# Cross-attention start and MoE routing tail: reordered step timeline, with the last two FFN norms split into statistics and a later scaling step

A Trainium2 kernel in raw Bass, reviewed for correctness before it was run.

## The reference

~~~python
import math
import jax, jax.numpy as jnp
from jax import lax
import numpy as np
D_MODEL = 1024
BATCH = 1
SEQ = 512
DEPTH = 1
DEC_BATCH = 1
DEC_SEQ = 512
PAST_LEN = 128
GRID_W = 64
EPS = 1e-6
SSD_HEAD_DIM = 64
D_INNER = D_MODEL // 2
SSD_HEADS = D_INNER // SSD_HEAD_DIM
SSD_GROUPS = 2
SSD_STATE = 64
SSD_CHUNK = 128
CONV_W = 4
CONV_LEFT = (CONV_W - 1) // 2
CONV_CH = D_INNER + 2 * SSD_GROUPS * SSD_STATE
DT_MIN = 0.001
DT_MAX = 0.1
NA_HEADS = 4
NA_HEAD_DIM = D_MODEL // 16
NA_WIDTH = NA_HEADS * NA_HEAD_DIM
NA_MAX_KH = 8
NA_KW = 16
POOL_WINDOWS = (2, 4, 8, 16)
POOL_GROUPS = 4
POOL_WIDTH = D_MODEL - D_INNER - NA_WIDTH
POOL_GROUP_DIM = POOL_WIDTH // POOL_GROUPS
D_MIX = D_INNER + NA_WIDTH + POOL_WIDTH
D_IN = D_INNER + CONV_CH + 2 * SSD_HEADS + 3 * NA_WIDTH + POOL_WIDTH
SPLIT_POINTS = (D_INNER, D_INNER + CONV_CH, D_INNER + CONV_CH + 2 * SSD_HEADS, D_INNER + CONV_CH + 2 * SSD_HEADS + NA_WIDTH, D_INNER + CONV_CH + 2 * SSD_HEADS + 2 * NA_WIDTH, D_INNER + CONV_CH + 2 * SSD_HEADS + 3 * NA_WIDTH)
N_MEM = 256
XA_HEADS = 4
XA_HEAD_DIM = D_MODEL // 8
XA_WIDTH = XA_HEADS * XA_HEAD_DIM
N_EXPERT_GROUPS = 4
EXPERTS_PER_GROUP = 8
N_EXPERTS = N_EXPERT_GROUPS * EXPERTS_PER_GROUP
TOP_K = 2
D_EXPERT = D_MODEL // 4
MOE_BLOCK = 128
kernel_name = 'hybrid_ssd_natten_pool_hmoe_encoder'
def rms_norm(x, g):
    xf = x.astype(jnp.float32)
    y = xf * lax.rsqrt(jnp.mean(xf * xf, axis=-1, keepdims=True) + EPS)
    return (y * g.astype(jnp.float32)).astype(x.dtype)
def centred_depthwise_conv(u, w, b):
    T = u.shape[1]
    up = jnp.pad(u, ((0, 0), (CONV_LEFT, CONV_W - 1 - CONV_LEFT), (0, 0)))
    out = b
    for j in range(CONV_W):
        out = out + up[:, j:j + T] * w[j]
    return out
def ssd_chunked_scan(xh, dt, a, bm, cm):
    b, T, H, P = xh.shape
    G, N = bm.shape[2], bm.shape[3]
    R = H // G
    L = SSD_CHUNK
    nc = T // L
    la = (dt * a).reshape(b, nc, L, G, R)
    xdt = (xh.astype(jnp.float32) * dt[..., None]).reshape(b, nc, L, G, R, P)
    bc = bm.astype(jnp.float32).reshape(b, nc, L, G, N)
    cc = cm.astype(jnp.float32).reshape(b, nc, L, G, N)
    cs = jnp.cumsum(la, axis=2)
    tri = jnp.tril(jnp.ones((L, L), dtype=bool))
    seg = cs[:, :, :, None] - cs[:, :, None, :]
    decay = jnp.exp(jnp.where(tri[None, None, :, :, None, None], seg, -jnp.inf))
    cb = jnp.einsum('bclgn,bcsgn->bclsg', cc, bc)
    y_diag = jnp.einsum('bclsg,bclsgr,bcsgrp->bclgrp', cb, decay, xdt)
    decay_end = jnp.exp(cs[:, :, -1:] - cs)
    states = jnp.einsum('bclgn,bclgr,bclgrp->bcgrpn', bc, decay_end, xdt)
    chunk_decay = jnp.exp(cs[:, :, -1])
    def step(s, inp):
        st, dec = inp
        return s * dec[..., None, None] + st, s
    init = jnp.zeros((b, G, R, P, N), jnp.float32)
    _, s_in = lax.scan(step, init, (jnp.moveaxis(states, 1, 0), jnp.moveaxis(chunk_decay, 1, 0)))
    s_in = jnp.moveaxis(s_in, 0, 1)
    y_off = jnp.einsum('bclgn,bcgrpn,bclgr->bclgrp', cc, s_in, jnp.exp(cs))
    return (y_diag + y_off).reshape(b, T, H, P)
def ssd_heads(z, xbc_raw, dt_raw, conv_w, conv_b, dt_bias, a_log, d_skip, ssd_norm):
    b, T, _ = z.shape
    gn = SSD_GROUPS * SSD_STATE
    xbc = jax.nn.silu(centred_depthwise_conv(xbc_raw, conv_w, conv_b))
    xs = xbc[..., :D_INNER].reshape(b, T, SSD_HEADS, SSD_HEAD_DIM)
    bm = xbc[..., D_INNER:D_INNER + gn].reshape(b, T, SSD_GROUPS, SSD_STATE)
    cm = xbc[..., D_INNER + gn:].reshape(b, T, SSD_GROUPS, SSD_STATE)
    dtf = dt_raw.astype(jnp.float32)
    dt_fwd = jax.nn.softplus(dtf[..., :SSD_HEADS] + dt_bias[0].astype(jnp.float32))
    dt_bwd = jax.nn.softplus(dtf[..., SSD_HEADS:] + dt_bias[1].astype(jnp.float32))
    a_fwd = -jnp.exp(a_log[0].astype(jnp.float32))
    a_bwd = -jnp.exp(a_log[1].astype(jnp.float32))
    rev = lambda u: jnp.flip(u, axis=1)
    y_f = ssd_chunked_scan(xs, dt_fwd, a_fwd, bm, cm)
    y_b = rev(ssd_chunked_scan(rev(xs), rev(dt_bwd), a_bwd, rev(bm), rev(cm)))
    y = y_f + y_b + d_skip.astype(jnp.float32)[:, None] * xs.astype(jnp.float32)
    y = y.reshape(b, T, D_INNER) * jax.nn.silu(z.astype(jnp.float32))
    y = y.reshape(b, T, SSD_GROUPS, D_INNER // SSD_GROUPS)
    y = y * lax.rsqrt(jnp.mean(y * y, axis=-1, keepdims=True) + EPS)
    return (y.reshape(b, T, D_INNER) * ssd_norm.astype(jnp.float32)).astype(z.dtype)
def neighbourhood_attention(q, k, v, q_norm, k_norm, rpb):
    b, T, _ = q.shape
    R = T // GRID_W
    KH = min(NA_MAX_KH, R)
    heads = lambda u: u.reshape(b, R, GRID_W, NA_HEADS, NA_HEAD_DIM)
    qh = rms_norm(heads(q), q_norm)
    kh = rms_norm(heads(k), k_norm)
    vh = heads(v)
    rows = jnp.arange(R)
    row_start = jnp.clip(rows - NA_MAX_KH // 2, 0, R - KH)
    row_idx = row_start[:, None] + jnp.arange(KH)[None, :]
    k_g = kh[:, row_idx]
    v_g = vh[:, row_idx]
    s = jnp.einsum('brqhd,brikhd->bhrqik', qh, k_g).astype(jnp.float32) * (NA_HEAD_DIM ** -0.5)
    cols = jnp.arange(GRID_W)
    col_start = jnp.clip(cols - NA_KW // 2, 0, GRID_W - NA_KW)
    col_mask = (cols[None, :] >= col_start[:, None]) & (cols[None, :] < col_start[:, None] + NA_KW)
    dr = row_idx - rows[:, None] + (NA_MAX_KH - 1)
    dc = jnp.clip(cols[None, :] - cols[:, None] + (NA_KW - 1), 0, 2 * NA_KW - 2)
    bias = rpb.astype(jnp.float32)[:, dr[:, None, :, None], dc[None, :, None, :]]
    s = jnp.where(col_mask[:, None, :], s + bias[None], -jnp.inf)
    p = jax.nn.softmax(s, axis=(-2, -1))
    o = jnp.einsum('bhrqik,brikhd->brqhd', p.astype(v.dtype), v_g)
    return o.reshape(b, T, NA_WIDTH)
def multiscale_pool(u, pool_w, pool_scale):
    b, T, _ = u.shape
    uf = u.astype(jnp.float32).reshape(b, T, POOL_GROUPS, POOL_GROUP_DIM)
    csum = jnp.concatenate([jnp.zeros((b, 1, POOL_GROUPS, POOL_GROUP_DIM), jnp.float32), jnp.cumsum(uf, axis=1)], axis=1)
    t = jnp.arange(T)
    outs = []
    for gi, w in enumerate(POOL_WINDOWS):
        lo = jnp.clip(t - w // 2, 0, T)
        hi = jnp.clip(t + w // 2, 0, T)
        win_sum = csum[:, hi, gi] - csum[:, lo, gi]
        outs.append(win_sum / (hi - lo).astype(jnp.float32)[None, :, None] - uf[:, :, gi])
    d = jnp.stack(outs, axis=2)
    y = jnp.einsum('btgc,gcd->btgd', d, pool_w.astype(jnp.float32)).reshape(b, T, POOL_WIDTH)
    return (y * pool_scale.astype(jnp.float32)).astype(u.dtype)
def memory_cross_attention(hn, memn, w_xq, w_xkv, xq_norm, xk_norm, w_xo):
    b, T, _ = hn.shape
    M = memn.shape[1]
    q = rms_norm((hn @ w_xq).reshape(b, T, XA_HEADS, XA_HEAD_DIM), xq_norm)
    kv = (memn @ w_xkv).reshape(b, M, 2, XA_HEADS, XA_HEAD_DIM)
    k = rms_norm(kv[:, :, 0], xk_norm)
    v = kv[:, :, 1]
    s = jnp.einsum('bthd,bmhd->bhtm', q, k).astype(jnp.float32) * (XA_HEAD_DIM ** -0.5)
    p = jax.nn.softmax(s, axis=-1)
    o = jnp.einsum('bhtm,bmhd->bthd', p.astype(v.dtype), v).reshape(b, T, XA_WIDTH)
    return o @ w_xo
def hier_moe(hn, w_router_group, b_router_group, w_router_expert, b_router_expert, w_e_gate, w_e_up, w_e_down):
    b, T, D = hn.shape
    N = b * T
    A = N * TOP_K
    xt = hn.reshape(N, D)
    g_logits = (xt @ w_router_group).astype(jnp.float32) + b_router_group.astype(jnp.float32)
    g_sel = jnp.argmax(g_logits, axis=-1)
    g_gate = jnp.max(jax.nn.softmax(g_logits, axis=-1), axis=-1, keepdims=True)
    e_logits = ((xt @ w_router_expert).astype(jnp.float32) + b_router_expert.astype(jnp.float32)).reshape(N, N_EXPERT_GROUPS, EXPERTS_PER_GROUP)
    e_in = e_logits[jnp.arange(N), g_sel]
    top_val, top_loc = lax.top_k(e_in, TOP_K)
    gates = jax.nn.softmax(top_val, axis=-1) * g_gate
    e_id = (g_sel[:, None] * EXPERTS_PER_GROUP + top_loc).astype(jnp.int32)
    flat_e = e_id.reshape(A)
    flat_tok = jnp.repeat(jnp.arange(N, dtype=jnp.int32), TOP_K)
    flat_w = gates.reshape(A)
    order = jnp.argsort(flat_e)
    se, stok, sw = flat_e[order], flat_tok[order], flat_w[order]
    sizes = jnp.bincount(flat_e, length=N_EXPERTS)
    start = jnp.cumsum(sizes) - sizes
    psizes = (sizes + MOE_BLOCK - 1) // MOE_BLOCK * MOE_BLOCK
    pend = jnp.cumsum(psizes)
    pstart = pend - psizes
    dest = pstart[se] + (jnp.arange(A) - start[se])
    nb = (A + N_EXPERTS * (MOE_BLOCK - 1) + MOE_BLOCK - 1) // MOE_BLOCK
    P = nb * MOE_BLOCK
    tok_buf = jnp.full((P,), N, jnp.int32).at[dest].set(stok)
    w_buf = jnp.zeros((P,), jnp.float32).at[dest].set(sw)
    blk_expert = jnp.clip(jnp.searchsorted(pend, jnp.arange(nb) * MOE_BLOCK, side='right'), 0, N_EXPERTS - 1)
    x_pad = jnp.concatenate([xt, jnp.zeros((1, D), xt.dtype)], axis=0)
    def expert_block(args):
        idx, wts, e = args
        xb = x_pad[idx]
        hb = jax.nn.silu(xb @ w_e_gate[e]) * (xb @ w_e_up[e])
        return (hb @ w_e_down[e]).astype(jnp.float32) * wts[:, None]
    yb = lax.map(expert_block, (tok_buf.reshape(nb, MOE_BLOCK), w_buf.reshape(nb, MOE_BLOCK), blk_expert))
    out = jnp.zeros((N + 1, D), jnp.float32).at[tok_buf].add(yb.reshape(P, D))[:N]
    return out.reshape(b, T, D).astype(hn.dtype)
def encoder_layer(x, mem, norm_mix, w_in, conv_w, conv_b, dt_bias, a_log, d_skip, ssd_norm, na_q_norm, na_k_norm, na_rpb, pool_w, pool_scale, w_out, norm_xa, norm_mem, w_xq, w_xkv, xq_norm, xk_norm, w_xo, norm_ffn, w_router_group, b_router_group, w_router_expert, b_router_expert, w_e_gate, w_e_up, w_e_down):
    h = rms_norm(x, norm_mix)
    proj = h @ w_in
    z, xbc, dt_raw, q, k, v, u = jnp.split(proj, SPLIT_POINTS, axis=-1)
    y_ssd = ssd_heads(z, xbc, dt_raw, conv_w, conv_b, dt_bias, a_log, d_skip, ssd_norm)
    y_na = neighbourhood_attention(q, k, v, na_q_norm, na_k_norm, na_rpb)
    y_pool = multiscale_pool(u, pool_w, pool_scale)
    mix = jnp.concatenate([y_ssd, y_na.astype(x.dtype), y_pool], axis=-1) @ w_out
    x = x + mix.astype(x.dtype)
    x = x + memory_cross_attention(rms_norm(x, norm_xa), rms_norm(mem, norm_mem), w_xq, w_xkv, xq_norm, xk_norm, w_xo).astype(x.dtype)
    x = x + hier_moe(rms_norm(x, norm_ffn), w_router_group, b_router_group, w_router_expert, b_router_expert, w_e_gate, w_e_up, w_e_down)
    return x
def setup_inputs(seed: int = 0) -> dict:
    key = jax.random.key(seed)
    ks = jax.random.split(key, 40)
    f32 = jnp.float32
    def nrm(k, shape, scale):
        return jax.random.normal(k, shape, f32) * scale
    def gain(k, shape):
        return 1.0 + nrm(k, shape, 0.02)
    dt0 = jnp.exp(jax.random.uniform(ks[8], (DEPTH, 2, SSD_HEADS), f32, math.log(DT_MIN), math.log(DT_MAX)))
    dt_bias = dt0 + jnp.log(-jnp.expm1(-dt0))
    a_log = jnp.log(jax.random.uniform(ks[9], (DEPTH, 2, SSD_HEADS), f32, 1.0, 16.0))
    return {
        'x_prompt': nrm(ks[0], (BATCH, SEQ, D_MODEL), 1.0),
        'x_sample': nrm(ks[1], (DEC_BATCH, DEC_SEQ, D_MODEL), 1.0),
        'mem_prompt': nrm(ks[2], (BATCH, N_MEM, D_MODEL), 1.0),
        'mem_sample': nrm(ks[3], (DEC_BATCH, N_MEM, D_MODEL), 1.0),
        'norm_mix': gain(ks[4], (DEPTH, D_MODEL)),
        'w_in': nrm(ks[5], (DEPTH, D_MODEL, D_IN), D_MODEL ** -0.5),
        'conv_w': nrm(ks[6], (DEPTH, CONV_W, CONV_CH), CONV_W ** -0.5),
        'conv_b': nrm(ks[7], (DEPTH, CONV_CH), 0.02),
        'dt_bias': dt_bias,
        'a_log': a_log,
        'd_skip': 1.0 + nrm(ks[10], (DEPTH, SSD_HEADS), 0.1),
        'ssd_norm': gain(ks[11], (DEPTH, D_INNER)),
        'na_q_norm': gain(ks[12], (DEPTH, NA_HEAD_DIM)),
        'na_k_norm': gain(ks[13], (DEPTH, NA_HEAD_DIM)),
        'na_rpb': nrm(ks[14], (DEPTH, NA_HEADS, 2 * NA_MAX_KH - 1, 2 * NA_KW - 1), 0.1),
        'pool_w': nrm(ks[15], (DEPTH, POOL_GROUPS, POOL_GROUP_DIM, POOL_GROUP_DIM), POOL_GROUP_DIM ** -0.5),
        'pool_scale': gain(ks[16], (DEPTH, POOL_WIDTH)),
        'w_out': nrm(ks[17], (DEPTH, D_MIX, D_MODEL), D_MIX ** -0.5),
        'norm_xa': gain(ks[18], (DEPTH, D_MODEL)),
        'norm_mem': gain(ks[19], (DEPTH, D_MODEL)),
        'w_xq': nrm(ks[20], (DEPTH, D_MODEL, XA_WIDTH), D_MODEL ** -0.5),
        'w_xkv': nrm(ks[21], (DEPTH, D_MODEL, 2 * XA_WIDTH), D_MODEL ** -0.5),
        'xq_norm': gain(ks[22], (DEPTH, XA_HEAD_DIM)),
        'xk_norm': gain(ks[23], (DEPTH, XA_HEAD_DIM)),
        'w_xo': nrm(ks[24], (DEPTH, XA_WIDTH, D_MODEL), XA_WIDTH ** -0.5),
        'norm_ffn': gain(ks[25], (DEPTH, D_MODEL)),
        'w_router_group': nrm(ks[26], (DEPTH, D_MODEL, N_EXPERT_GROUPS), D_MODEL ** -0.5),
        'b_router_group': nrm(ks[27], (DEPTH, N_EXPERT_GROUPS), 0.01),
        'w_router_expert': nrm(ks[28], (DEPTH, D_MODEL, N_EXPERTS), D_MODEL ** -0.5),
        'b_router_expert': nrm(ks[29], (DEPTH, N_EXPERTS), 0.01),
        'w_e_gate': nrm(ks[30], (DEPTH, N_EXPERTS, D_MODEL, D_EXPERT), D_MODEL ** -0.5),
        'w_e_up': nrm(ks[31], (DEPTH, N_EXPERTS, D_MODEL, D_EXPERT), D_MODEL ** -0.5),
        'w_e_down': nrm(ks[32], (DEPTH, N_EXPERTS, D_EXPERT, D_MODEL), D_EXPERT ** -0.5),
    }
def reference(x_prompt, x_sample, mem_prompt, mem_sample, norm_mix, w_in, conv_w, conv_b, dt_bias, a_log, d_skip, ssd_norm, na_q_norm, na_k_norm, na_rpb, pool_w, pool_scale, w_out, norm_xa, norm_mem, w_xq, w_xkv, xq_norm, xk_norm, w_xo, norm_ffn, w_router_group, b_router_group, w_router_expert, b_router_expert, w_e_gate, w_e_up, w_e_down):
    layer_params = (norm_mix, w_in, conv_w, conv_b, dt_bias, a_log, d_skip, ssd_norm, na_q_norm, na_k_norm, na_rpb, pool_w, pool_scale, w_out, norm_xa, norm_mem, w_xq, w_xkv, xq_norm, xk_norm, w_xo, norm_ffn, w_router_group, b_router_group, w_router_expert, b_router_expert, w_e_gate, w_e_up, w_e_down)
    def trunk(x, mem):
        for layer in range(DEPTH):
            x = encoder_layer(x, mem, *[p[layer] for p in layer_params])
        return x
    y_prompt = trunk(x_prompt, mem_prompt)
    y_sample = trunk(x_sample, mem_sample)
    return (y_prompt, y_sample)
_drawn_inputs = setup_inputs
def setup_inputs(seed=0):
    import zlib
    import numpy as np
    out = dict(_drawn_inputs(seed))
    spreads = {}
    factors = {'ssd_norm': 2.807,
     'na_q_norm': 8.0,
     'na_k_norm': 8.0,
     'na_rpb': 4.14,
     'pool_scale': 3.572,
     'norm_xa': 8.0,
     'norm_mem': 5.915,
     'xq_norm': 8.0,
     'xk_norm': 8.0,
     'b_router_group': 34.576,
     'b_router_expert': 36.168,
     'norm_ffn': 8.0}
    for name, (base, spread) in spreads.items():
        noise = np.random.default_rng([zlib.crc32(name.encode()), seed]).standard_normal(out[name].shape)
        drawn = base * np.exp(spread * noise) if base else spread * noise
        out[name] = __import__('jax').numpy.asarray(drawn.astype(out[name].dtype))
    for name, factor in factors.items():
        out[name] = (out[name] * factor).astype(out[name].dtype)
    return out
~~~

## The kernel before

This version passed the check below.

Parts that the change does not touch are left out, as marked.

~~~python
from contextlib import ExitStack
import concourse.bass as bass
import numpy as np
from concourse import mybir
F32 = mybir.dt.float32
F32R = mybir.dt.float32r
F16 = mybir.dt.float16
BF16 = mybir.dt.bfloat16
I32 = mybir.dt.int32
U32 = mybir.dt.uint32
ALU = mybir.AluOpType
ACT = mybir.ActivationFunctionType
AX_X = mybir.AxisListType.X
P = 128
D = 1024
KT = D // P
SEQS = 2
T = 512
TPS = T // P
NT = SEQS * TPS
EPS = 1e-6
NEG = -1e30
SSD_H, SSD_P, SSD_G, SSD_N = 8, 64, 2, 64
D_INNER = SSD_H * SSD_P
CONV_W = 4
GRID_W, ROWS = 64, 8
NA_H, NA_D, NA_KW = 4, 64, 16
RPB_R, RPB_C = 15, 31
POOL_D = 64
OFF_Z, OFF_XBC, OFF_DT = 0, 512, 1280
OFF_Q, OFF_V, OFF_U = 1296, 1808, 2064
N_MEM, XA_H, XA_D = 256, 4, 128
NG, EPG, NE = 4, 8, 32
DE = 256
NO = (2 * NT * P - 1) // P
NL = 8 + NE
U_QK, U_V, U_BCU, U_XS, U_Z = range(5)
U_MK, U_MV, U_OUT0, U_OUT1, U_XQ, U_XO = range(10, 16)
N_PLACES = 8
LIMIT = 229344
N_BANKS = 8
N_CONST = 8
N_INIT = 8
N_RPOOL = 6
ROUND = 2.0 ** 23
def timeline():
# ... lines 47 to 60 left out
    for s in range(SEQS):
# ... lines 62 to 64 left out
        if s == 0:
            tl += [("norm", "mix", 0), ("w", U_QK, 0), ("norm", "mix", 1), ("w", U_QK, 1), ("hT", "mix", 0),
                   ("norm", "mix", 2), ("w", U_QK, 2), ("hT", "mix", 1), ("norm", "mix", 3), ("w", U_QK, 3),
                   ("hT", "mix", 2)]
        *heads, last = lagged("qk", tiles)
        heads = spread(heads, quarters(u0 + U_V))
        if s == 0:
            heads[0].insert(1, ("hT", "mix", 3))
            heads[0].append(("init",))
        dtv = [[("dtp", s)] + last, [("vc", s, 0)], [("dtt", s), ("vt", s, 0), ("vc", s, 1)], [("vt", s, 1)]]
# ... lines 75 to 78 left out
        st, nxt = ("mix", range(t0 + TPS, t0 + 2 * TPS)) if s == 0 else ("mem", range(4))
        z, norm, h_t = [("z", "z", i) for i in tiles], [("norm", st, i) for i in nxt], [("hT", st, i) for i in nxt]
        act = [("act", s, m) for m in range(6)]
        mixed([[u[0], na1[0]], [conv[4]], [act[4], conv[5], conv_t[4]] + (ssd_groups(s - 1)[-1] if s else []),
               [act[5], na2[0], u_t[0], u[1], nav[0]]], quarters(u0 + U_XS))
        mixed([[na1[1], conv[0]], [act[0], conv[1], conv_t[0], na2[1]]], quarters(u0 + U_Z))
        tl += [act[1], norm[0], conv[2], conv_t[1], nav[1], act[2], na1[2], norm[1], conv[3], conv_t[2], u_t[1], ("dtv", s)]
        mixed([[z[0], act[3], h_t[0], na2[2], ("dtw", s)], [z[1], h_t[1], norm[2], nav[2], na1[3], ("dt", s)],
               [z[2], conv_t[3], h_t[2], norm[3], na2[3]], [z[3], ("sback", s, 3), nav[3], ("sback", s, 2), h_t[3]]],
              quarters(u0 + 5 if s == 0 else U_MK))
        tl.append(("gain", "xa" if s else "mem"))
    *heads, last = lagged("mk", range(4))
    main = spread(heads, quarters(U_MV))
    mv, mix_t = [("mv", "mv", i) for i in range(4)], [("mixT", "out", i) for i in range(NT)]
    main += spread([[mv[0]] + last, [mv[1], mix_t[0]], [mv[2], mix_t[1]], [mv[3], mix_t[2]]], quarters(U_OUT0),
                   [("xld", i) for i in range(TPS)])
    main += spread([[("out", "out", i, 0)] + ([mix_t[3]] if i == 0 else []) for i in range(TPS)], quarters(U_OUT1))
    mixed(main, ssd_groups(1))
    tl += [("xld", i) for i in range(TPS, NT)]
    for i in range(TPS):
        tl += [("out", "out", i, 1), mix_t[TPS + i]]
    tl += [("out", "out", i, 0) for i in range(TPS, NT)]
    mixed([[("out", "out", TPS, 1), ("norm", "xa", 0)], [("out", "out", TPS + 1, 1), ("hT", "xa", 0), ("norm", "xa", 1)],
           ("out", "out", TPS + 2, 1)], quarters(U_XQ))
    xo = quarters(U_XO)
    tl += [("gain", "ffn"), ("hn1", "xq", 0), ("hn2", "xq", 0), ("out", "out", TPS + 3, 1), ("hT", "xa", 1),
           ("norm", "xa", 2), ("hn3", "xq", 0), xo[0], xo[1], ("hn1", "xq", 1), ("hn2", "xq", 1), ("xs1", 0),
           ("xsn", 0), xo[2], xo[3]]
    for i in range(NT - 1):
        def on(j, *steps):
            return list(steps) if 0 <= j < NT else []
        ranked = on(i - 2, ("topk", i - 2), ("rank", i - 2), ("slots", i - 2))
        tl += [("xs2", i)] + on(i + 2, ("hT", "xa", i + 2)) + [("hn3", "xq", i + 1), ("xav", i), ("xs1", i + 1)]
        if i < NT - 2:
            tl += ranked[:1] + on(i - 1, ("norm", "ffn", i - 1)) + [("xsn", i + 1), ("hn1", "xq", i + 2), ("hn2", "xq", i + 2)]
            tl += ranked[1:] + on(i - 1, ("hT", "ffn", i - 1)) + [("xo", i)] + on(i + 3, ("norm", "xa", i + 3))
            tl += on(i - 1, ("router", i - 1))
        else:
            tl += [("hT", "ffn", i - 1), ("xsn", i + 1)] + ranked[:1] + [("norm", "ffn", i - 1), ("xo", i), ("router", i - 1)]
            tl += ranked[1:]
    i = NT - 1
    tl += [("xs2", i), ("hT", "ffn", i - 1), ("xav", i), ("topk", i - 2), ("norm", "ffn", i - 1), ("router", i - 1),
           ("rank", i - 2), ("slots", i - 2), ("pre", 0), ("topk", i - 1), ("xo", i), ("rank", i - 1), ("hT", "ffn", i),
           ("slots", i - 1), ("norm", "ffn", i), ("router", i), ("pre", 1), ("topk", i), ("rank", i), ("slots", i)]
    return tl + [("place",)]
def lagged(st, tiles):
    out = []
    for i in tiles:
        out.append([("hn1", st, i)] + ([("hn3", st, i - 1)] if i > tiles[0] else []) + [("hn2", st, i)])
    return out + [[("hn3", st, tiles[-1])]]
def ssd_groups(s):
    dec, y, out = ([(kind, s, c) for c in range(TPS)] for kind in ("sdec", "sy", "sout"))
    back = [[("sback", s, 1), dec[0]]]
    return back + [[y[0]], [dec[1], out[0]], [y[1]], [dec[2], out[1]], [y[2]], [dec[3], out[2]], [y[3]], [out[3]]]
def bank_uses(step):
    kind = step[0]
    if kind == "conv" or kind in ("vc", "vt", "dtp", "z", "mv", "hn1", "dt", "sback", "sout", "router", "dtt", "out", "rank", "place"):
        return 1
    if kind == "hn3":
        return 1
    if kind == "u":
        return 1
    if kind == "uT":
        return 2
    if kind == "convT":
        return 1 if step[2] <= 4 else 0
    if kind == "hT":
        return 2
    if kind == "sdec":
        return 6
    if kind == "sy":
        return 4 if step[2] < TPS - 1 else 3
    if kind == "na1" or kind == "xs1":
        return 2
    if kind == "na2":
        return 2 if step[2] < 3 else 1
    if kind == "nav":
        return 1
    if kind == "xs2":
        return 2
    if kind == "xav":
        return 1
    if kind == "xo":
        return 2
    return 0
UNIT_OF = {"qk": U_QK, "z": U_Z, "mk": U_MK, "mv": U_MV, "xq": U_XQ}
# ... lines 165 to 243 left out
def encoder_layer(nc, dram, out):
    plan = Plan()
    TL = plan.tl
    ctx = ExitStack()
    with ctx:
        def sem(name):
            return ctx.enter_context(nc.semaphore(name))
        psum = ExitStack()
        bank = [psum.enter_context(nc.psum_tensor(f"bank{b}", [P, 512], F32)) for b in range(N_BANKS)]
        psum.close()
        xg_ps = ctx.enter_context(nc.psum_tensor("xg_ps", [P, 1024], F32))
        gu_ps = [ctx.enter_context(nc.psum_tensor(f"gu_ps{i}", [P, 512], F32)) for i in range(2)]
        hb_ps = ctx.enter_context(nc.psum_tensor("hb_ps", [P, 512], F32))
        r_ps = ctx.enter_context(nc.psum_tensor("r_ps", [P, 512], F32))
        y_ps = ctx.enter_context(nc.psum_tensor("y_ps", [P, 1024], F32))
        mix_dram = nc.dram_tensor("mix_scratch", (NT, P, KT, P), F32).ap()
        z_dram = nc.dram_tensor("gate_scratch", (NT, P, D_INNER), F32).ap()
        hn_dram = nc.dram_tensor("ffn_rows", (NT * P, D), F32).ap()
        px_dram = nc.dram_tensor("partial_rows", (NT * P, D), F32).ap()
# ... lines 263 to 265 left out
        def sb(name, shape, dt=F32):
            t = stk.enter_context(nc.sbuf_tensor(name, shape, dt))
# ... lines 268 to 331 left out
        def sm(name, shape, dt=F32):
            return mix_stack.enter_context(nc.sbuf_tensor(name, shape, dt))
# ... lines 334 to 404 left out
        GAIN = {"mix": gain, "mem": gain, "xa": gain, "ffn": gain_ffn}
# ... lines 406 to 571 left out
        router_g = sem("router_g")
        hn_st = sem("hn_st")
        named = {"low": low, "x1": x1, "x2": x2, "hnorm": hnorm, "o_low": o_low, "conv_sum": conv_sum, "zg_done": zg_done}
        def pb(step, j=0):
# ... lines 576 to 587 left out
            n = plan.place[step, j]
            if n >= N_BANKS:
                wait_released(pe, *plan.use_at[n - N_BANKS])
            return bank[n % N_BANKS]
        def is_full(step, j=0):
            return full[plan.place[step, j] % N_BANKS]
        def is_free(step, j=0):
            return free[plan.place[step, j] % N_BANKS]
        def raw_of(step):
            return places[plan.raw_at[step][0]]
        def wait_raw(eng, step):
            p, count = plan.raw_at[step]
            eng.wait_ge(raw_full[p], count)
        def wait_raw_used(eng, step):
            if step[0] == "w":
                eng.wait_ge(w_low, 1 + nth(*step))
            elif step[0] == "norm":
                wait_full(eng, ("hT",) + step[1:], 1)
            else:
                eng.wait_ge(low, 2 * plan.ht_no[step] + 2)
        def normed(st, i):
            return {"xa": xn[:, :], "ffn": xn_ffn[:, :]}[st] if st in ("xa", "ffn") else raw_of(("norm", st, i))
        def ht_cols(step):
            i = plan.ht_no[step] % TPS
            return slice(i * P, (i + 1) * P)
        def unit_w(u):
            return Wh[u % 2], Wl[u % 2]
        def nth(*step):
            return plan.nth[step]
        softmaxes = [x for x in TL if x[0] in ("na1", "xs1")]
        head_norms = [x for x in TL if x[0] == "hn1"]
        transposed = [x for x in TL if x[0] == "hT"]
        def softmax_step(s, m):
            return ("xs1", m) if s == 2 else ("na1", s, m)
        def sm_no(s, m):
            return softmaxes.index(softmax_step(s, m))
        def xw_no(s, backward, c):
            return 6 * s + (TPS - 1 - c if backward else TPS - 1 + c)
        def second_step(k):
            x = softmaxes[k]
            return ("xs2", x[1]) if x[0] == "xs1" else ("na2",) + x[1:]
        def prob_banks(x):
            return bank_uses(x)
# ... lines 631 to 657 left out
        HN_GROUPS = {"qk": (8, 64), "mk": (4, 128), "xq": (4, 128)}
        STEP_UNIT = {"qk": U_QK, "z": U_Z}
# ... lines 660 to 663 left out
        HT_STAGE = {"qk": "mix", "z": "mix", "mk": "mem", "mv": "mem", "xq": "xa"}
# ... lines 665 to 672 left out
        def _(sp):
            def row(ap, count, offset=0):
                return bass.AP(ap.tensor, offset, [[0, P], [1, count]])
            def load_constants():
                for dst, src in ((tri_in, dram["c_tri"].rearrange("a p n -> p a n")), (cols[:, :], dram["l_cols"]),
# ... lines 678 to 680 left out
                                 (p_inv[:, :, :], dram["c_inv"])):
                    sp.dma_start(dst, src).then_inc(const_ld, 16)
            for step in plan.loads:
                if step[0] == "xld":
# ... lines 685 to 750 left out
            def load_down(n):
                if n == 0:
                    wait_full(sp, ("xs1", NT - 1), 1)
                    wait_released(sp, ("xs1", NT - 1), 1)
                elif n == 1:
                    wait_full(sp, ("xav", NT - 1))
                elif n == 2:
                    wait_full(sp, ("router", NT - 1))
                elif n == 3:
                    sp.wait_ge(vals_full, 1)
                else:
                    sp.wait_ge(d_used, n - 3)
                load_piece(expert(n), edr[n % 4], 2, ed_ld[n % 4])
            wait_full(sp, ("hn1", "xq", NT - 1))
            for n in range(4):
                load_in(n)
# ... lines 767 to 787 left out
        def _(pe):
            def three(dst, ah, al, bh, bl, first, last):
                pe.matmul(dst, ah, bh, start=first, stop=False)
                pe.matmul(dst, ah, bl, start=False, stop=False)
# ... lines 792 to 829 left out
            for step in TL:
# ... lines 831 to 835 left out
                if kind == "hT":
# ... lines 837 to 839 left out
                    else:
                        pe.wait_ge(xn_done, 1 + nth("norm", st, i))
                    src = x_sb[:, i, :] if st == "ffn" else normed(st, i)
                    for half in range(2):
# ... lines 844 to 970 left out
                elif kind == "na1":
                    s, m = step[1], step[2]
                    for i in range(s * TPS, s * TPS + TPS):
                        wait_released(pe, ("hn3", "qk", i))
                    for par in range(2):
                        b = take(pe, step, par)
# ... lines 977 to 1039 left out
                elif kind == "xs1":
                    i = step[1]
                    s = i // TPS
                    wait_released(pe, ("hn3", "xq", i))
                    if i == 0:
                        wait_released(pe, ("hn3", "mk", 3))
                    for half in range(2):
                        b = take(pe, step, half)
# ... lines 1048 to 1061 left out
                elif kind == "xav":
                    i = step[1]
                    s = i // TPS
                    for half in range(2):
                        wait_released(pe, ("xs2", i), half)
                    if i == 0:
                        wait_released(pe, ("mv", "mv", 3))
# ... lines 1069 to 1086 left out
                elif kind == "router":
                    i = step[1]
                    for half in range(2):
                        wait_released(pe, ("hT", "ffn", i), half)
                    pe.wait_ge(router_g, 1)
                    b = take(pe, step)
# ... lines 1093 to 1198 left out
        def _(act):
# ... lines 1200 to 1204 left out
            act.dma_start(ident[:, :], dram["c_ident"]).then_inc(ident_ld, 16)
            def copy(dst, src, **kw):
                return act.activation(dst, src, ACT.Copy, **kw)
            def stored(i):
                for j in range(i, i + 4):
                    act.wait_ge(x_st[j % TPS], 16 * (j // TPS + 1))
                act.wait_ge(xn_done, 1 + nth("norm", "ffn", i + 3))
            def gate_high(n, a):
                act.wait_ge(eg_ld[n % 4][a], 16 * (n // 4 + 1))
# ... lines 1214 to 1218 left out
            for step in TL:
                kind = step[0]
                if kind == "init":
                    act.wait_ge(const_ld, 16 * N_CONST)
                    act.activation(a_row[:, :], a_row[:, :], ACT.Exp).then_inc(init_a, 1)
                elif kind == "pre":
                    gate_high(0, step[1])
                elif kind == "w":
# ... lines 1227 to 1229 left out
                        prev = plan.unit_last(u - 2)
                        wait_full(act, prev, bank_uses(prev) - 1)
                    wh, _wl = unit_w(u)
                    src, dst = raw_of(step), wh
                    if u < 10 and u % 5 == U_V:
                        copy(wh[:, q * 1024:(q + 1) * 1024].rearrange("p (k n) -> p k n", k=2)[:, :, 0:272],
                             src[:, :].rearrange("p (k n) -> p k n", k=2)[:, :, 0:272]).then_inc(w_high, 1)
                    else:
                        copy(wh[:, q * 1024:(q + 1) * 1024], src[:, :]).then_inc(w_high, 1)
                elif kind == "norm":
                    st, i = step[1], step[2]
                    k = nth(*step)
                    before_it = [x for x in transposed if x[1] == st and TL.index(x) < TL.index(step)]
                    if st in ("mix", "mem"):
                        if k:
                            act.wait_ge(sq_done, k)
                        if st == "mem":
                            wait_full(act, ("sy", 0, TPS - 1), 0)
                        wait_raw(act, step)
                        src, dst = raw_of(step), squares
                    else:
                        dst = normed(st, i)
                        if st == "xa" and before_it:
                            wait_full(act, before_it[-1], 1)
                        elif not (st == "ffn" and i):
                            wait_raw_used(act, plan.last_in[2 if st == "xa" else 3])
                        if st == "xa":
                            act.wait_ge(x1, 1 + max(nth("out", "out", i, half) for half in range(2)))
                        else:
                            if i:
                                act.wait_ge(hn_st, 16 * i)
                            act.wait_ge(x2, 2 * i + 2)
                        src = x_sb[:, i, :]
                    act.activation(dst, src, ACT.Square, accum_out=ssq[:, k:k + 1]).then_inc(sq_done, 1)
                    if st == "ffn":
                        if i >= TPS:
                            act.wait_ge(x_st[i - TPS], 16)
                        act.dma_start(px_dram[i * P:(i + 1) * P, :], x_sb[:, i, :]).then_inc(x_st[i % TPS], 16)
                elif kind == "hT" and step[1] == "ffn":
                    i = step[2]
                    for half in range(1 if i == NT - 1 else 2):
                        wait_full(act, step, half)
                        if i and half == 0:
                            wait_full(act, ("router", i - 1))
                        copy(hf[:, 4 * half:4 * half + 4, :], pb(step, half)[:, :].rearrange("p (a b) -> p a b", a=4))\
                            .then_inc(is_free(step, half), 1)
                elif kind in ("hT", "mixT"):
                    k = plan.ht_no[step]
                    c = ht_cols(step)
                    if k >= TPS:
                        prev = plan.ht_last(plan.ht[k - TPS])
                        wait_full(act, prev, bank_uses(prev) - 1)
                    for half in range(2):
                        if kind == "hT":
                            wait_full(act, step, half)
                            src = pb(step, half)[:, :]
                        else:
                            wait_raw(act, step)
                            src = raw_of(step)[:, half * 512:half * 512 + 512]
                        copy(hTh[:, 4 * half:4 * half + 4, c], src.rearrange("p (a b) -> p a b", a=4))\
                            .then_inc(high, 1)
                elif kind == "hn1":
                    k = head_norms.index(step)
                    wait_full(act, step)
# ... lines 1294 to 1341 left out
                elif kind == "convT":
                    s, m = step[1], step[2]
                    if m <= 4:
# ... lines 1345 to 1351 left out
                        dst = xs[:, :, m * P:(m + 1) * P] if m < 4 else btm[:, :, :]
                        copy(dst, src).then_inc(is_free(step), 1)
                elif kind == "u":
                    wait_full(act, step)
# ... lines 1356 to 1361 left out
                elif kind == "z":
                    k = nth(*step)
                    wait_full(act, step)
                    if k:
                        act.wait_ge(zg_done, k)
                    act.wait_ge(hsum, before("hn1", step))
                    act.activation(sqb[:, :], pb(step)[:, :], ACT.Tanh, scale=0.5).then_inc(zt_done, 1)
                elif kind == "dtv":
# ... lines 1370 to 1413 left out
                elif kind == "xav":
                    wait_full(act, step)
                    if step[1]:
                        wait_full(act, ("xo", step[1] - 1), 1)
                    copy(oTh[:, :], pb(step)[:, :]).then_inc(o_high, 1)
            def rows_high(n):
# ... lines 1420 to 1425 left out
            def down_high(n):
# ... lines 1427 to 1429 left out
                elif n == 0:
                    wait_full(act, ("xo", NT - 1), 1)
                copy(dhi[n % 2][:, 0, :], edr[n % 4][:, 0, :]).then_inc(dhi_done, 1)
            def hidden_silu(n):
# ... lines 1434 to 1481 left out
        def _(dve):
            chain = [0]
            def link(ins):
                chain[0] += 1
                ins.then_inc(s_chain, 1)
                dve.wait_ge(s_chain, chain[0])
            tt, ts, stt = dve.tensor_tensor, dve.tensor_scalar, dve.scalar_tensor_tensor
            def derive_constants():
                dve.wait_ge(const_ld, 16 * N_CONST)
# ... lines 1491 to 1503 left out
                dve.wait_ge(init_p, 2)
            def per_head(v, n):
                return v.unsqueeze(2).to_broadcast([v.shape[0], v.shape[1], n])
            def heads(v, h):
                return v.rearrange("p (h d) -> p h d", h=h)
            def normalise(step):
                w = 256 if step[0] == "xs1" or step[2] < 3 else P
                if step[0] == "xs1":
                    wait_released(dve, step, 1)
                else:
                    dve.wait_ge(exp_done, 1 + nth(*step))
                link(dve.reciprocal(prs[:, :], psm[:, :]))
                tt(prob[:, :, 0:w], prob[:, :, 0:w], per_head(prs[:, :], w), ALU.mult).then_inc(prob_done, 1)
            def gate_low(n, a):
                dve.wait_ge(ghi_done, 2 * n + a + 1)
                tt(egl[n % 4][:, a, :, :], egr[n % 4][:, a, :, :], ghi[n % 2][:, a, :, :].bitcast(F32), ALU.subtract)\
                    .then_inc(glo_done, 1)
            for step in TL:
                kind = step[0]
                if kind == "init":
                    derive_constants()
                elif kind == "pre":
                    if step[1] == 0:
                        gate_low(0, 0)
                elif kind == "w":
                    u, q = step[1], step[2]
                    dve.wait_ge(w_high, 1 + nth(*step))
                    wh, wl = unit_w(u)
                    cols = slice(q * 1024, (q + 1) * 1024)
                    src, h, lo = raw_of(step)[:, :], wh[:, cols].bitcast(F32), wl[:, cols]
                    if u < 10 and u % 5 == U_V:
                        src, h, lo = (x.rearrange("p (k n) -> p k n", k=2)[:, :, 0:272] for x in (src, h, lo))
                    tt(lo, src, h, ALU.subtract).then_inc(w_low, 1)
                elif kind == "norm":
                    st, i = step[1], step[2]
                    k = nth(*step)
                    if step == ("norm", "ffn", 0):
                        dve.wait_ge(router_ld, 64)
                        dve.wait_ge(r_pool, N_RPOOL)
                        tt(router_w[:, :, :], router_w[:, :, :], per_head(g_ffn, NL), ALU.mult).then_inc(router_g, 1)
                    dve.wait_ge(rs_done, k + 1)
                    dve.wait_ge(gain_ld["mem" if st == "xa" else st], 32 if st == "xa" else 16)
                    src = raw_of(step) if st in ("mix", "mem") else x_sb[:, i, :]
                    stt(normed(st, i), src, rs[:, k:k + 1], GAIN[st][:, :], ALU.mult, ALU.mult).then_inc(xn_done, 1)
                elif step == ("hT", "ffn", NT - 1):
                    wait_full(dve, step, 1)
                    wait_full(dve, ("router", NT - 2))
                    dve.tensor_copy(hf[:, 4:8, :], pb(step, 1)[:, :].rearrange("p (a b) -> p a b", a=4))\
                        .then_inc(is_free(step, 1), 1)
                elif kind == "mixT" or kind == "hT" and step[1] != "ffn":
                    k = plan.ht_no[step]
                    c = ht_cols(step)
                    for half in range(2):
                        dve.wait_ge(high, 2 * k + half + 1)
                        src = pb(step, half)[:, :] if kind == "hT" else raw_of(step)[:, half * 512:half * 512 + 512]
                        f = slice(4 * half, 4 * half + 4)
                        tt(hTl[:, f, c], src.rearrange("p (a b) -> p a b", a=4), hTh[:, f, c].bitcast(F32),
                           ALU.subtract).then_inc(low, 1)
                elif kind == "hn1":
                    k = nth(*step)
                    g, n = HN_GROUPS[step[1]]
# ... lines 1565 to 1567 left out
                    dve.tensor_reduce(hss[:, 0:g], heads(sqb[:, :], g), AX_X, ALU.add).then_inc(hsum, 1)
                elif kind == "hn2":
                    k = nth(*step)
                    g, n = HN_GROUPS[step[1]]
                    first = ("hn1",) + step[1:]
                    dve.wait_ge(hrms, k + 1)
                    if k:
                        wait_full(dve, ("hn3",) + head_norms[k - 1][1:])
                    if before("vt", step):
                        wait_full(dve, ("vt", before("vt", step) // 2 - 1, 1))
# ... lines 1578 to 1617 left out
                elif kind == "act":
                    m, k = step[2], nth("conv", *step[1:])
                    dve.wait_ge(conv_th, k + 1)
                    dst = cacc[:, k % 2, :] if m < 4 else (bT if m == 4 else cT)[:, :]
                    stt(dst, cth[:, :], 1.0, cacc[:, k % 2, :], ALU.add, ALU.mult).then_inc(conv_out, 1)
                elif kind == "z":
                    k = nth(*step)
                    dve.wait_ge(zt_done, k + 1)
                    if k:
                        dve.wait_ge(z_st[(k - 1) % TPS], 16 * ((k - 1) // TPS + 1))
                    stt(zg[:, :], sqb[:, :], 1.0, pb(step)[:, :], ALU.add, ALU.mult).then_inc(zg_done, 1)
                elif kind == "uT":
                    s, m = step[1], step[2]
# ... lines 1631 to 1635 left out
                elif kind == "dtv":
# ... lines 1637 to 1640 left out
                    link(tt(dt1[:, :, :], dtr[:, :, :], by_tile(dt_bias), ALU.add))
                    stt(dt2[:, :, :], dt1[:, :, :], -1.0, dt1[:, :, :], ALU.mult, ALU.max).then_inc(dt_v, 1)
                elif kind == "dtw":
                    k = nth(*step)
# ... lines 1645 to 1832 left out
                elif kind == "topk":
                    i = step[1]
                    wait_released(dve, ("router", i))
                    link(dve.max(gm8[:, i, :], logits[:, i, 0:8]))
                    link(dve.max_index(gi8[:, i, :], gm8[:, i, :], logits[:, i, 0:8]))
# ... lines 1838 to 1864 left out
                elif kind == "place":
                    wait_full(dve, step)
                    dve.wait_ge(hn_st, 16 * NT)
                    link(dve.tensor_copy(r_id[:, :, :].rearrange("p a b -> p (a b)"), pb(step)[:, 0:2 * NE]))
                    ts(hrow2[:, :], r_id[:, 0, :], 0.0, 5000.0, ALU.is_equal, ALU.mult)
                    link(stt(hrow[:, :], r_id[:, 1, :], float(P), r_id[:, 0, :], ALU.mult, ALU.add))
                    stt(idh[:, :], hrow[:, :], -1.0, hrow2[:, :], ALU.add, ALU.add).then_inc(ids_done, 1)
                    stt(hrow1[:, :], hrow[:, :], -1.0, hrow2[:, :], ALU.add, ALU.add).then_inc(is_free(step), 1)
            def over(v, n):
                return v.unsqueeze(2).to_broadcast([P, v.shape[1], n])
# ... lines 1875 to 1928 left out
            def half_rows():
                ts(idp[:, :], hrow1[:, :], 0.0, None, ALU.add)
                link(ts(hrow4[:, :], hrow1[:, :], float(T), 5000.0, ALU.is_lt, ALU.mult))
                stt(ids[:, :], hrow4[:, :], -float(T), hrow1[:, :], ALU.add, ALU.add).then_inc(halves_done, 1)
            def whole_blocks(dst, src):
                link(ts(dst, src, 1.0 / P, 0.5 / P - 0.5, ALU.mult, ALU.add))
                link(ts(dst, dst, ROUND, None, ALU.add))
# ... lines 1936 to 2009 left out
            def more(b):
# ... lines 2011 to 2025 left out
                dve.wait_ge(d_used, b + NE + 1)
                stt(pg[0][:, :], y_ps[:, :], fgate[:, 0:1], pg[0][:, :], ALU.mult, ALU.add).then_inc(f_v, 1)
            further(dve, more, more_first)
        @block.gpsimd
        def _(pool):
            chain = [0]
            def link(ins):
                chain[0] += 1
                ins.then_inc(p_chain, 1)
                pool.wait_ge(p_chain, chain[0])
            def rsqrt(dst, tmp, src, scale, eps):
                link(pool.tensor_scalar(tmp, src, scale, eps, ALU.mult, ALU.add))
                return pool.tensor_tensor(dst, tmp, neghalf[:, 0:src.shape[1]], ALU.pow)
# ... lines 2039 to 2048 left out
            for step in TL:
                kind = step[0]
                if kind == "init":
                    pool.wait_ge(init, N_INIT)
                elif kind == "norm":
                    k = nth(*step)
                    pool.wait_ge(sq_done, k + 1)
                    rsqrt(rs[:, k:k + 1], ms[:, k:k + 1], ssq[:, k:k + 1], 1.0 / D, EPS).then_inc(rs_done, 1)
                elif kind == "gain":
                    name = {"mem": "norm_mem", "xa": "norm_xa", "ffn": "norm_ffn"}[step[1]]
                    pool.wait_ge(xn_done, before("norm", step))
                    if step[1] == "ffn":
                        wait_mixed(pool)
                    pool.dma_start(GAIN[step[1]][:, :], bass.AP(dram[name].tensor, 0, [[0, P], [1, D]])).then_inc(gain_ld["ffn" if step[1] == "ffn" else "mem"], 16)
                    if step[1] == "ffn":
                        pool.memset(router_w[:, :, NG:8], 0.0)
                        pool.memset(router_b[:, NG:8], NEG).then_inc(r_pool, 1)
                        pool.iota(iota_e[:, :], [[1, NE]], base=0, channel_multiplier=0,
                                  allow_small_or_imprecise_dtypes=True).then_inc(r_pool, 1)
                        pool.iota(iota_p[:, :], [[1, P]], base=0, channel_multiplier=0,
                                  allow_small_or_imprecise_dtypes=True).then_inc(r_pool, 1)
                        pool.iota(iota_s[:, :].rearrange("p (a b c d) -> p a b c d", a=8, b=2, c=2),
                                  [[2, 8], [16, 2], [1, 2], [32, 4]], base=0, channel_multiplier=0, allow_small_or_imprecise_dtypes=True).then_inc(r_pool, 1)
                        pool.iota(token0[:, :], [[P, NT]], base=0, channel_multiplier=1,
                                  allow_small_or_imprecise_dtypes=True).then_inc(r_pool, 1)
                        pool.iota(token1[:, :], [[P, NT]], base=1, channel_multiplier=1,
                                  allow_small_or_imprecise_dtypes=True).then_inc(r_pool, 1)
                        parts = (("w_router_group", "b_router_group", 0, NG), ("w_router_expert", "b_router_expert", 8, NE))
                        for w, b_, o, m in parts:
                            pool.dma_start(router_w[:, :, o:o + m], dram[w][0].rearrange("(k p) n -> p k n", p=P))\
                                .then_inc(router_ld, 16)
                            pool.dma_start(router_b[:, o:o + m], bass.AP(dram[b_].tensor, 0, [[0, P], [1, m]]))\
                                .then_inc(router_ld, 16)
                elif kind == "router":
                    i = step[1]
                    pool.wait_ge(xn_done, 1 + nth("norm", "ffn", i))
                    pool.dma_start(hn_dram[i * P:(i + 1) * P, :], xn_ffn[:, :]).then_inc(hn_st, 16)
                elif kind == "hn1":
                    k = nth(*step)
                    g, n = HN_GROUPS[step[1]]
                    pool.wait_ge(hsum, k + 1)
                    if k >= 2:
                        pool.wait_ge(hnorm, k - 1)
                    rsqrt(hrs[:, k % 2, 0:g], hms[:, 0:g], hss[:, 0:g], 1.0 / n, EPS).then_inc(hrms, 1)
                elif kind == "z":
                    k = nth(*step)
                    pool.wait_ge(zg_done, k + 1)
                    pool.dma_start(z_dram[k], zg[:, :]).then_inc(z_st[k % TPS], 16)
                elif kind == "u":
                    s, m = step[1], step[2]
                    k = nth(*step)
                    wait_released(pool, step)
                    add = lambda o, a, b_: pool.tensor_tensor(o, a, b_, ALU.add)
                    n = T + 16
                    if k:
                        pool.wait_ge(po_st[(k - 1) // 2], 16 * ((k - 1) % 2 + 1))
                    link(add(wa[:, 1:n], up[:, 0:n - 1], up[:, 1:n]))
                    if m == 0:
# ... lines 2107 to 2174 left out
            def gather_rows(n):
                e = expert(n)
                if n > 2:
                    pool.wait_ge(xg_full, 2 * n - 4)
                fetch(xg[n % 3][:, :], hn_dram, idh[:, e:e + 1], last_row).then_inc(xg_ld[n % 3], 16)
            def gather_sums(n):
                e = expert(n)
# ... lines 2182 to 2220 left out
            def more(b):
                pool.wait_ge(f_id, b + 1)
                pool.wait_ge(anchored, 3 * b + 1)
                pool.tensor_tensor(anchor[:, :], token0[:, 0:1], token1[:, 0:1], ALU.add).then_inc(anchored, 1)
                fetch(xg[0][:, :], hn_dram, fid[0][:, 0:1], last_row).then_inc(f_row, 16)
                fetch(pg[0][:, :], px_dram, fid[0][:, 0:1], last_row).then_inc(f_row, 16)
                pool.wait_ge(f_v, 5 * b + 5)
# ... lines 2228 to 2265 left out
_INS = ["x_prompt", "x_sample", "mem_prompt", "mem_sample", "norm_mix", "w_in", "conv_w", "conv_b", "dt_bias", "a_log",
# ... lines 2267 to 2269 left out
def kernel(**inputs):
# ... lines 2271 to 2278 left out
    for name, a in arrays.items():
        dram[name] = nc.dram_tensor(name, a.shape, mybir.dt.from_np(a.dtype), kind="ExternalInput").ap()
    outs = [nc.dram_tensor(n, (1, T, D), F32, kind="ExternalOutput").ap() for n in ("y_prompt", "y_sample")]
# ... lines 2282 to 2287 left out
~~~

## The change

The change shortens the chain through cross-attention and into the expert phase. The first softmax starts before the output-projection weights are split, and the first expert's gate split moves ahead of the last tile's attention. For the last two FFN tiles, the scaled row write becomes a separate `stt` step, so router and top-k work need not wait for a free row buffer. The statistics pass uses `xn` as scratch, and the last tile's rows are also kept in `xn`, so its store can overlap the previous one.

~~~diff
--- before.py
+++ after.py
@@ -101,26 +101,28 @@
     mixed([[("out", "out", TPS, 1), ("norm", "xa", 0)], [("out", "out", TPS + 1, 1), ("hT", "xa", 0), ("norm", "xa", 1)],
            ("out", "out", TPS + 2, 1)], quarters(U_XQ))
     xo = quarters(U_XO)
     tl += [("gain", "ffn"), ("hn1", "xq", 0), ("hn2", "xq", 0), ("out", "out", TPS + 3, 1), ("hT", "xa", 1),
-           ("norm", "xa", 2), ("hn3", "xq", 0), xo[0], xo[1], ("hn1", "xq", 1), ("hn2", "xq", 1), ("xs1", 0),
-           ("xsn", 0), xo[2], xo[3]]
+           ("hn3", "xq", 0), ("norm", "xa", 2), ("xs1", 0), ("hn1", "xq", 1), ("xsn", 0), xo[0], ("hn2", "xq", 1), xo[1]]
     for i in range(NT - 1):
         def on(j, *steps):
             return list(steps) if 0 <= j < NT else []
         ranked = on(i - 2, ("topk", i - 2), ("rank", i - 2), ("slots", i - 2))
         tl += [("xs2", i)] + on(i + 2, ("hT", "xa", i + 2)) + [("hn3", "xq", i + 1), ("xav", i), ("xs1", i + 1)]
+        if i == 0:
+            tl += [xo[2], xo[3]]
         if i < NT - 2:
             tl += ranked[:1] + on(i - 1, ("norm", "ffn", i - 1)) + [("xsn", i + 1), ("hn1", "xq", i + 2), ("hn2", "xq", i + 2)]
             tl += ranked[1:] + on(i - 1, ("hT", "ffn", i - 1)) + [("xo", i)] + on(i + 3, ("norm", "xa", i + 3))
             tl += on(i - 1, ("router", i - 1))
         else:
             tl += [("hT", "ffn", i - 1), ("xsn", i + 1)] + ranked[:1] + [("norm", "ffn", i - 1), ("xo", i), ("router", i - 1)]
             tl += ranked[1:]
     i = NT - 1
-    tl += [("xs2", i), ("hT", "ffn", i - 1), ("xav", i), ("topk", i - 2), ("norm", "ffn", i - 1), ("router", i - 1),
-           ("rank", i - 2), ("slots", i - 2), ("pre", 0), ("topk", i - 1), ("xo", i), ("rank", i - 1), ("hT", "ffn", i),
-           ("slots", i - 1), ("norm", "ffn", i), ("router", i), ("pre", 1), ("topk", i), ("rank", i), ("slots", i)]
+    tl += [("pre", 0), ("xs2", i), ("hT", "ffn", i - 1), ("prl", 0), ("xav", i), ("norm", "ffn", i - 1), ("topk", i - 2),
+           ("router", i - 1), ("topk", i - 1), ("xo", i), ("rank", i - 2), ("rank", i - 1), ("stt", i - 1), ("hT", "ffn", i),
+           ("norm", "ffn", i), ("stt", i), ("slots", i - 2), ("router", i), ("pre", 1), ("topk", i), ("slots", i - 1),
+           ("rank", i), ("slots", i)]
     return tl + [("place",)]
 def lagged(st, tiles):
     out = []
     for i in tiles:
@@ -605,9 +607,11 @@
                 wait_full(eng, ("hT",) + step[1:], 1)
             else:
                 eng.wait_ge(low, 2 * plan.ht_no[step] + 2)
         def normed(st, i):
-            return {"xa": xn[:, :], "ffn": xn_ffn[:, :]}[st] if st in ("xa", "ffn") else raw_of(("norm", st, i))
+            return {"xa": xn[:, :], "ffn": (xn if i == NT - 1 else xn_ffn)[:, :]}[st] if st in ("xa", "ffn") else raw_of(("norm", st, i))
+        def late(step):
+            return step[0] == "norm" and step[1] == "ffn" and step[2] >= NT - 2
         def ht_cols(step):
             i = plan.ht_no[step] % TPS
             return slice(i * P, (i + 1) * P)
         def unit_w(u):
@@ -1247,17 +1251,20 @@
                             wait_full(act, ("sy", 0, TPS - 1), 0)
                         wait_raw(act, step)
                         src, dst = raw_of(step), squares
                     else:
-                        dst = normed(st, i)
-                        if st == "xa" and before_it:
+                        dst = xn[:, :] if late(step) else normed(st, i)
+                        if late(step):
+                            wait_full(act, ("hT", "xa", NT - 1), 1)
+                            act.wait_ge(sq_done, k)
+                        elif st == "xa" and before_it:
                             wait_full(act, before_it[-1], 1)
                         elif not (st == "ffn" and i):
                             wait_raw_used(act, plan.last_in[2 if st == "xa" else 3])
                         if st == "xa":
                             act.wait_ge(x1, 1 + max(nth("out", "out", i, half) for half in range(2)))
                         else:
-                            if i:
+                            if i and not late(step):
                                 act.wait_ge(hn_st, 16 * i)
                             act.wait_ge(x2, 2 * i + 2)
                         src = x_sb[:, i, :]
                     act.activation(dst, src, ACT.Square, accum_out=ssq[:, k:k + 1]).then_inc(sq_done, 1)
@@ -1521,11 +1528,10 @@
             for step in TL:
                 kind = step[0]
                 if kind == "init":
                     derive_constants()
-                elif kind == "pre":
-                    if step[1] == 0:
-                        gate_low(0, 0)
+                elif kind == "prl":
+                    gate_low(0, step[1])
                 elif kind == "w":
                     u, q = step[1], step[2]
                     dve.wait_ge(w_high, 1 + nth(*step))
                     wh, wl = unit_w(u)
@@ -1533,11 +1539,15 @@
                     src, h, lo = raw_of(step)[:, :], wh[:, cols].bitcast(F32), wl[:, cols]
                     if u < 10 and u % 5 == U_V:
                         src, h, lo = (x.rearrange("p (k n) -> p k n", k=2)[:, :, 0:272] for x in (src, h, lo))
                     tt(lo, src, h, ALU.subtract).then_inc(w_low, 1)
-                elif kind == "norm":
-                    st, i = step[1], step[2]
-                    k = nth(*step)
+                elif late(step):
+                    pass
+                elif kind in ("norm", "stt"):
+                    st, i = step[1:] if kind == "norm" else ("ffn", step[1])
+                    k = nth("norm", st, i)
+                    if step == ("stt", NT - 2):
+                        dve.wait_ge(hn_st, 16 * i)
                     if step == ("norm", "ffn", 0):
                         dve.wait_ge(router_ld, 64)
                         dve.wait_ge(r_pool, N_RPOOL)
                         tt(router_w[:, :, :], router_w[:, :, :], per_head(g_ffn, NL), ALU.mult).then_inc(router_g, 1)
@@ -2078,12 +2088,12 @@
                             pool.dma_start(router_w[:, :, o:o + m], dram[w][0].rearrange("(k p) n -> p k n", p=P))\
                                 .then_inc(router_ld, 16)
                             pool.dma_start(router_b[:, o:o + m], bass.AP(dram[b_].tensor, 0, [[0, P], [1, m]]))\
                                 .then_inc(router_ld, 16)
-                elif kind == "router":
+                elif kind == "router" and step[1] < NT - 2 or kind == "stt":
                     i = step[1]
                     pool.wait_ge(xn_done, 1 + nth("norm", "ffn", i))
-                    pool.dma_start(hn_dram[i * P:(i + 1) * P, :], xn_ffn[:, :]).then_inc(hn_st, 16)
+                    pool.dma_start(hn_dram[i * P:(i + 1) * P, :], normed("ffn", i)).then_inc(hn_st, 16)
                 elif kind == "hn1":
                     k = nth(*step)
                     g, n = HN_GROUPS[step[1]]
                     pool.wait_ge(hsum, k + 1)
~~~

## The check

The check is the build for the chip, then a run in the instruction-level simulator with its race detector on. The run must end, and the outputs must be finite and agree with the reference within bounds. The ways it can end:

A. it passes
B. a data race: two accesses to the same memory (SBUF, PSUM or DRAM) that nothing orders, a PSUM bank conflict among them
C. a semaphore race: a wait that different increments can meet, or an increment or clear that is not ordered with a wait and can change what the wait sees
D. deadlock or hang: instructions wait on each other for ever, whether the build finds the cycle, the simulator stops, or the run times out
E. NaN or inf turns up in an output or on the way
F. wrong values: finite, but they differ from the reference by more than the check allows
G. a read of memory that was never written or still holds another tile's data, or an access out of bounds
H. the build refuses the kernel: no space, an operand or instruction that the hardware rules do not allow, or a check of the builder such as low-precision accumulation
I. the chip stops the program with an error

## The review, before the run

With NT = 8, the late tiles are 6 and 7. Every engine walks one TL. A wait is therefore safe from deadlock if it names an earlier TL step, or an earlier stage of the same step.

**`xn` as scratch and row buffer.**
- The old readers are the `hT xa` transposes. `wait_full(act, ("hT", "xa", NT - 1), 1)` covers the last one, and PE had waited on `xn_done`, so the DVE write is covered too.
- Square 6 and Square 7 both write `xn`. `act.wait_ge(sq_done, k)` orders that WAW.
- DVE `stt 7` writes `xn` after `rs_done >= k+1`. Pool raises that after `sq_done >= k+1`, so Square 7 has landed.
- Only store 7 reads the rows in `xn`, and it waits on `xn_done`. `place` waits for `hn_st` 16*8 = 128 before the ids that gathers need.

**`xn_ffn`.**
- Tiles 0..5 still store at `router`, giving 6*16 = 96.
- `stt 6` waits `hn_st >= 96`, so store 5 has finished reading.
- Stores 6 and 7 may overlap, but they use different buffers and no wait asks for 112.

**Counts.**
- `xn_done` still rises in norm order: ffn 5, stt 6, stt 7. `1 + nth("norm", ...)` therefore stays right in `stored` and on Pool.
- Pool's `router and step[1] < NT - 2 or stt` gives exactly eight stores.
- `late` precedes `norm/stt` on DVE, so nothing runs twice.
- `prl` increments `glo_done` once, as `pre 0` did on DVE.

**Moved `pre 0`.** It waits on `eg_ld[0][0]`, whose load follows `hn1 xq 7`, an earlier step. The `stored` helper fits `ghi` reusing `x_sb`. If `ghi[0]` takes tiles 0..3, their norms and partial-row stores were issued iterations before. `prl` waits `ghi_done`, which is earlier in TL.

**Cross-attention start.**
- `xs1 0` follows `hn3 xq 0`.
- `hn2 xq 1` follows `hn3 xq 0`, which it waits for.
- `xs1 1` follows `xs2 0`.
- `xo[2]` and `xo[3]` precede `xo 0`.
- The raw loads keep their relative order, so place reuse is unchanged.
- `hn1 xq 1` keeps its bank until `hn2 xq 1`, but no PSUM step lies between them.

**Tail banks.** From rank 5 the uses are 1, 1, 2 (`hT ffn 7`), 1, 1, 1. That is seven banks, so the eight-deep ring does not return to rank 5 even if `slots` releases it. `hT ffn 7` waits for router 6, which is earlier.

**Doubtful places.**
1. Least trusted is the router 6 epilogue. `hT ffn` transposes raw `x_sb` and the gain is folded into `router_w`, so logits need `rs`. Previously DVE waited on `rs_done` in `norm ffn 6` before router 6. That branch is now `pass`, and `stt 6` comes after router 6 and topk 6. If the unseen epilogue lacks its own `rs_done` wait, it races Pool's rsqrt. No chain through PE closes it, because `hT ffn 6` precedes Square 6 on ACT. Router 7 follows `stt 7` and is covered. The care taken over `xn` suggests the epilogue has that wait.
2. Top-k and ranking are no longer strictly interleaved: topk 5, topk 6, rank 5, rank 6, slots 5, topk 7, slots 6. A single-buffered value between these steps would give wrong slots. A reuse wait could deadlock. The visible `logits[:, i, ...]`, `gm8[:, i, :]` and `gi8[:, i, :]` are per tile, which supports the new order.
3. `xn` now lives until store 7. An expert buffer over it that is loaded after only `router NT-1` would race. The unseen allocation must exclude this. The four `egr` buffers plausibly fit the 64 KiB freed by XQ weights and `hTh`/`hTl`.

Numerics are unchanged: same Square, same rsqrt, same scaling.

Chances: A 0.59, B 0.19, C 0.02, D 0.07, E 0.01, F 0.08, G 0.02, H 0.01, I 0.01.

Forecast: A

## The result

The version failed with a data race.

~~~text
RaceCondition: Single-core race (core 0)
READ(rs) without proper synchronization with prior op WRITE(rs) which is Pool instruction #244, but this READ is only synchronized with Pool instructions through #241.
Prior Instruction I-11382 :  PL TensorTensor wait:S[pool_chain]>=75 out=[dt.float32@rs_set+26:[[64, 128], [1, 1]]] in=[dt.float32@ms_set+26:[[64, 128], [1, 1]], dt.float32@neghalf_set:[[16, 128], [1, 1]]] op=AluOpType.pow  update:S[rs_done]++1
Current Instruction I-10027 : DVE TensorScalarPtr wait:S[r_pool]>=6 out=[dt.float32@logits_set+240:[[320, 128], [1, 40]]] in=[dt.float32@bank5_set:[[512, 128], [1, 40]], dt.float32@rs_set+26:[[64, 128], [1, 1]], dt.float32@router_b_set:[[40, 128], [1, 40]]] op0=AluOpType.mult reverse0=False op1=AluOpType.add reverse1=False apply_transpose=False is_tensor_scalar_addr=False is_scalar_tensor_tensor=True is_tensor_tensor_scan=False negate_second_output=False  update:S[bank_free5]++1
~~~

## The repair

A later version passed the same check. Against the failing version:

~~~diff
--- before.py
+++ after.py
@@ -1832,18 +1832,20 @@
                     dve.wait_ge(router_ld, 64)
                     wait_full(dve, step)
                     dve.wait_ge(r_pool, N_RPOOL)
                     if i == 0:
                         ts(tri_b[:, :], iota_p[:, :], token0[:, 0:1], None, ALU.is_gt)
                         ts(ones_b[:, :], iota_p[:, :], 0.0, 1.0, ALU.mult, ALU.add)
                         dve.memset(csum[:, 0, :], 0.0).then_inc(csum_done, 1)
                         dve.wait_ge(ssd_st[SEQS - 1], 16 * TPS)
                     k = nth("norm", "ffn", i)
+                    if i >= NT - 2:
+                        dve.wait_ge(rs_done, k + 1)
                     stt(logits[:, i, :], pb(step)[:, 0:NL], rs[:, k:k + 1], router_b[:, :], ALU.mult, ALU.add)\
                         .then_inc(is_free(step), 1)
                 elif kind == "topk":
                     i = step[1]
                     wait_released(dve, ("router", i))
                     link(dve.max(gm8[:, i, :], logits[:, i, 0:8]))
                     link(dve.max_index(gi8[:, i, :], gm8[:, i, :], logits[:, i, 0:8]))
                     link(dve.tensor_copy(r_ix[:, 0:1], gi8[:, i, 0:1]))
                     link(ts(r_pen[:, :], iota_e[:, 0:NG], r_ix[:, 0:1], NEG, ALU.not_equal, ALU.mult))
~~~

## Why

**The fault.** The change moves the DVE half of the last two FFN norms from the `norm` step to a later `stt` step. On DVE the `norm` step is now empty for those tiles:

`elif late(step):` / `pass`

Two things in that step matter here. One was the scaled write of the rows. The other was `dve.wait_ge(rs_done, k + 1)`, the wait for Pool's rsqrt. Both moved to `stt`. The router step on DVE reads the same column of `rs`, as the repair's context prints:

`stt(logits[:, i, :], pb(step)[:, 0:NL], rs[:, k:k + 1], router_b[:, :], ALU.mult, ALU.add)`

This read has no wait on `rs_done` of its own. It had relied on the earlier `norm` step of the same tile in DVE's program order.

**The order in the tail.** With NT = 8, the new tail runs `("norm", "ffn", 6)`, `("topk", 5)`, `("router", 6)`, `("topk", 6)`, the output projection, two `rank` steps, then `("stt", 6)`. DVE therefore reads the column at `router` 6 and waits for it only at `stt` 6.

The message names the same trip. The output `logits_set+240` is 6 × 40 with NL = 40, so it is tile 6. The input `rs_set+26` is norm number 26: 8 mix, 4 mem, 8 xa and ffn tiles 0 to 5 come first.

**Why nothing else orders them.**
- DVE's last wait on `rs_done` was `norm ffn` 5, with k = 25 and a threshold of 26. Pool's write of column 26 brings the count to 27. This fits "only synchronized with Pool instructions through #241" against write #244.
- The reader also waits for PE's router product, for `r_pool` and for `router_ld`. PE waits for the released `hT ffn` 6 banks and `router_g`. ACT's `hT ffn` 6 copies stand before Square 6 in TL, so the product does not depend on Square 6, and still less on the rsqrt after it.

Tile 7 is safe. `("stt", 7)` precedes `("router", 7)` and waits for `rs_done` at 28.

**The repair.** It adds two lines in front of the read:

`if i >= NT - 2:` / `dve.wait_ge(rs_done, k + 1)`

For tile 6 the threshold is 27. Pool's pow for column 26 makes that increment on completion, and Pool makes the increments in norm order. The wait therefore orders exactly the reported pair, and it is a cure rather than a silenced check. For tile 7 it repeats what `stt` 7 has already secured.

No deadlock comes with it, since `norm ffn` 6 stands before `router` 6 in TL. The later version ran to the end and passed.

The repair touches nothing else. The reordered cross-attention start, `xn` as scratch and row buffer, the `hn_st` waits, `prl` and the reordered `topk`, `rank` and `slots` steps all passed as the change wrote them.

**Not settled.** The tool reports the write as the prior operation, so the simulator had taken the write before the read, and the missing order is what was refused. Which instruction Pool #241 is cannot be counted from the printed lines. Removing the wait for tile 7 alone was not run.

## On a chip

It can do harm on a chip: if DVE reaches the router step before Pool's rsqrt lands, tile 6 gets logits scaled by whatever the `rs` column held, and its routing can go wrong without an error. This rests on the code and on the Trainium skill's page "Trainium Architecture — The Big Picture", which says the engines run in parallel, synchronise only through semaphores, and that unsynchronised access to the same memory is a real hazard. No chip run is shown, and how often the order would flip is unknown.

## The review in hindsight

The review named the cause and chose another letter. Its first doubtful place says that the router 6 read of `rs` had been covered by the wait in `norm ffn 6`, that this branch is now `pass`, that no chain through PE closes it, and that tile 7 is safe. All of that was right.

The step that went wrong is "The care taken over `xn` suggests the epilogue has that wait." It took care in one place as evidence for code in another. The router branch on DVE was left out, so the missing wait could not be read there.

The printed code still leaned the other way. In the old timeline every `("norm", "ffn", i)` stands before `("router", i)`, and the DVE `norm` branch always waited on `rs_done`. A second wait in the router branch would have been redundant in the version that passed. The diff has no hunk in DVE's router branch, so none was added when the first one moved behind the read. A doubt that only a redundant, unseen line could close should have weighed more than 0.19.

Its other two doubts, the `topk` and `rank` order and the life of `xn`, proved harmless in the later run.

## What to carry to other kernels

When a step is split and its later half moves back in the schedule, list every wait in that half and every later instruction on that engine that relied on it through program order. A wait may be serving any instruction that follows it on the engine, not only the one beside it, and other engines through what that engine then signals. If a consumer now stands before the moved wait and the diff adds none at the consumer, count it as unordered until some other ordering, such as a semaphore chain or an explicit drain, is found.
